# A change to a kernel

A Trainium2 kernel in raw Bass. Each change is traced through the code before it is run; then its result is given, and at the end why.

## The inputs

From the reference program:

~~~python
D_MODEL = 1024
BATCH = 1
SEQ = 512
DEPTH = 2
N_MEM = 256
EPS = 1e-6
POOL_WINDOWS = (2, 4, 8, 16)
POOL_MAX_W = max(POOL_WINDOWS)
POOL_GROUPS = len(POOL_WINDOWS)
POOL_WIDTH = D_MODEL // 2
POOL_GROUP_DIM = POOL_WIDTH // POOL_GROUPS
SGU_WIDTH = D_MODEL // 2
SGU_GROUPS = 4
SGU_GROUP_DIM = SGU_WIDTH // SGU_GROUPS
SGU_CHUNK = 128
EVEN_IN = POOL_WIDTH + 2 * SGU_WIDTH
DIL_HEADS = 8
DIL_HEAD_DIM = 64
DIL_WIDTH = DIL_HEADS * DIL_HEAD_DIM
DIL_PAIRS = ((128, 1), (512, 4), (2048, 16))
DIL_BLOCK = 128
ROPE_THETA = 500000.0
ROPE_DIM = DIL_HEAD_DIM // 4
RET_HEADS = 4
RET_HEAD_DIM = 128
RET_WIDTH = RET_HEADS * RET_HEAD_DIM
RET_CHUNK = 128
RET_THETA = 10000.0
ODD_SIZES = (DIL_WIDTH, DIL_WIDTH, DIL_WIDTH, RET_WIDTH, RET_WIDTH, RET_WIDTH, RET_WIDTH)
ODD_IN = sum(ODD_SIZES)
XATTN_HEADS = 4
XATTN_HEAD_DIM = D_MODEL // XATTN_HEADS
D_FF = -(-8 * D_MODEL // (3 * 256)) * 256
N_EVEN = (DEPTH + 1) // 2
N_ODD = DEPTH // 2
_drawn_inputs = setup_inputs
def setup_inputs(seed: int = 0) -> dict:
    key = jax.random.key(seed)
    ks = iter(jax.random.split(key, 32))
    f32 = jnp.float32
    def normal(shape, fan_in):
        return jax.random.normal(next(ks), shape, f32) * (fan_in ** -0.5)
    def gain(shape):
        return 1.0 + 0.02 * jax.random.normal(next(ks), shape, f32)
    return {
        "x": jax.random.normal(next(ks), (BATCH, SEQ, D_MODEL), f32),
        "mem": jax.random.normal(next(ks), (BATCH, N_MEM, D_MODEL), f32),
        "even_mix_norm": gain((N_EVEN, D_MODEL)),
        "even_w_in": normal((N_EVEN, D_MODEL, EVEN_IN), D_MODEL),
        "pool_w": normal((N_EVEN, POOL_GROUPS, POOL_GROUP_DIM, POOL_GROUP_DIM), POOL_GROUP_DIM),
        "pool_scale": gain((N_EVEN, POOL_WIDTH)),
        "sgu_norm": gain((N_EVEN, SGU_WIDTH)),
        "sgu_w": normal((N_EVEN, SGU_GROUPS, SGU_CHUNK, SGU_CHUNK), SGU_CHUNK),
        "sgu_b": gain((N_EVEN, SGU_GROUPS, SGU_CHUNK)),
        "even_w_out": normal((N_EVEN, POOL_WIDTH + SGU_WIDTH, D_MODEL), POOL_WIDTH + SGU_WIDTH),
        "odd_mix_norm": gain((N_ODD, D_MODEL)),
        "odd_w_in": normal((N_ODD, D_MODEL, ODD_IN), D_MODEL),
        "odd_w_out": normal((N_ODD, DIL_WIDTH + RET_WIDTH, D_MODEL), DIL_WIDTH + RET_WIDTH),
        "xattn_norm": gain((DEPTH, D_MODEL)),
        "mem_norm": gain((DEPTH, D_MODEL)),
        "xattn_wq": normal((DEPTH, D_MODEL, D_MODEL), D_MODEL),
        "xattn_wkv": normal((DEPTH, D_MODEL, 2 * D_MODEL), D_MODEL),
        "xattn_wo": normal((DEPTH, D_MODEL, D_MODEL), D_MODEL),
        "ffn_norm": gain((DEPTH, D_MODEL)),
        "ffn_w_gate_up": normal((DEPTH, D_MODEL, 2 * D_FF), D_MODEL),
        "ffn_w_down": normal((DEPTH, D_FF, D_MODEL), D_FF),
        "final_norm": gain((D_MODEL,)),
    }
def setup_inputs(seed=0):
    import zlib
    import numpy as np
    out = dict(_drawn_inputs(seed))
    spreads = {}
    factors = {'even_mix_norm': 3.057,
     'pool_scale': 4.463,
     'sgu_norm': 8.0,
     'sgu_b': 6.559,
     'odd_mix_norm': 4.555,
     'xattn_norm': 8.0,
     'mem_norm': 8.0,
     'ffn_norm': 3.24,
     'final_norm': 2.754}
    for name, (base, spread) in spreads.items():
        noise = np.random.default_rng([zlib.crc32(name.encode()), seed]).standard_normal(out[name].shape)
        drawn = base * np.exp(spread * noise) if base else spread * noise
        out[name] = __import__('jax').numpy.asarray(drawn.astype(out[name].dtype))
    for name, factor in factors.items():
        out[name] = (out[name] * factor).astype(out[name].dtype)
    return out
~~~

## The kernel

This version passes the check below. Parts that the changes do not touch are left out, as marked.

~~~python
from contextlib import ExitStack
import numpy as np
import concourse.bass as bass
from concourse import mybir
F32 = mybir.dt.float32
F32R = mybir.dt.float32r
ACT = mybir.ActivationFunctionType
ALU = mybir.AluOpType
AX = mybir.AxisListType
P = 128
D = 1024
S = 512
M = 256
KT = D // P
TT = S // P
MT = M // P
DFF = 2816
FT = DFF // P
EPS = 1e-6
LAYERS = 2
# ... lines 21 to 41 left out
A_K, A_XV, A_KV = 0, 8, 12
A_Q, A_XO, A_O, A_X = 0, 8, 16, 24
A_DN, A_F = 2 * FT, 2 * FT + KT
KV_ACC = (0, A_KV + A_MIX0 + A_X + A_F + B_MIX1)
# ... lines 46 to 54 stand in the diff
    def add(name, s):
        at[name] = len(who)
        who.extend(s)
    add("mem row", "v")
    add(("row", 0), "v")
    for layer in range(LAYERS):
        if layer:
            add(("mean", 3), "v")
            add(("row", 3), "v")
            add(("ds", 0), "v" * 8)
            for p in range(DIL_H // 2):
                add(("dt", 2 * p), "aaa")
                add(("dt", 2 * p + 1), "aaa")
                if p + 1 < DIL_H // 2:
                    add(("ds", p + 1), "v" * 8)
            for h in range(RET_H):
                add(("kt", h), "a")
            add(("rs", 0), "v")
            for h in range(RET_H):
                add(("kv", h), "v")
            for name, h in RET_ORDER:
                if name != "rv":
                    add((name, h), "v")
        add(("mean", 3 * layer + 1), "v")
        add(("row", 3 * layer + 1), "v")
        for name, h in X_ORDER:
# ... lines 81 to 90 stand in the diff
BLOCK = {0: (0, 512), 1: (512, 384), 3: (896, 128), 2: (1024, 256)}
ROWS = {0: (0, 128), 1: (128, 256), 2: (384, 384), 3: (768, 512)}
def program(nc, d):
    who, aux_at = aux_plan()
    with ExitStack() as ctx:
        def sem(name):
            return ctx.enter_context(nc.semaphore(name))
        def fixed(name, shape, dt=F32):
            return ctx.enter_context(nc.sbuf_tensor(name, shape, dt))
        base = (nc.sbuf_base + 31) // 32 * 32
        fixed("arena", [P, 130 * 256])
        def at(name, kib, shape, dt=F32):
            return nc.alloc_sbuf_tensor_at(name, shape, dt, offset=int(base + kib * 1024))
# ... lines 104 to 142 left out
        dp = at("dp", 72, [P, 2, 1280])
        inner = at("inner", 72, [P, RET_H, S])
        states = at("states", 82, [P, RET_H, 3 * P])
        dpt = at("dpt", 120, [P, 2, 1280])
# ... lines 147 to 153 stand in the diff
        w_lo = fixed("w_lo", [P, RING, UW], F32R)
        memT = fixed("memT", [P, KT, M])
        tmp = fixed("tmp", [P, 4, S])
        junk = tmp[:, 0:2, :].rearrange("p a b -> p (a b)")
        fin_g = memT[:, 0:KT // 2, :].rearrange("p a b -> p (a b)")
        warm = fixed("warm", [P, 1])
        warm_w = at("warm_w", 126, [P, P])
        sqsum = fixed("sqsum", [P, S])
        rstd_row = fixed("rstd_row", [P, S])
        rstd_mrow = fixed("rstd_mrow", [P, M])
        ident = fixed("ident", [P, P])
        vecs = fixed("vecs", [P, C_ALL])
        invcnt = fixed("invcnt", [P, 4, PAD])
        mean_w = fixed("mean_w", [P, 1])
# ... lines 168 to 171 left out
        var_e = fixed("var_e", [P, TT])
        var_m = fixed("var_m", [P, MT])
        var_v = fixed("var_v", [P, TT])
        rstd_tok = fixed("rstd_tok", [P, TT])
# ... lines 176 to 187 left out
        auxs = [ctx.enter_context(nc.psum_tensor(f"aux{i}", [P, 512], F32)) for i in range(4)]
# ... lines 189 to 193 left out
        acc_drained = sem("acc_drained")
        aux_done = sem("aux_done")
        aux_free_v = sem("aux_free_v")
# ... lines 197 to 212 left out
        sq_ready = sem("sq_ready")
        sq_added = sem("sq_added")
# ... lines 215 to 217 left out
        rstd_ready = sem("rstd_ready")
# ... lines 219 to 242 left out
        dve_step = sem("dve_step")
# ... lines 244 to 251 left out
        out_ready_v = sem("out_ready_v")
        out_ready_a = sem("out_ready_a")
        out_in = sem("out_in")
        def lin(c, i, k):
            return c if i is None else i * k + c
        def aux_free(eng, t):
            if t >= 4:
                w = who[t - 4]
                eng.wait_ge(aux_free_v if w == "v" else aux_free_a, who[:t - 3].count(w))
        def slot_free(eng, n, i=None):
            ends, count = used[n]
            eng.wait_ge(acc_done if ends else unit_used, lin(count, i, RING))
# ... lines 264 to 266 left out
        ROUND = {0: 1, 1: 3, 2: 4, 3: 5, 4: 6, 5: 7, 6: 8}
# ... lines 268 to 280 left out
        def freed_v(t):
            return who[:t + 1].count("v")
        def freed_a(t):
            return who[:t + 1].count("a")
        def half(e):
            return slice(e * (S // 2), (e + 1) * (S // 2))
        used, mid = [], [0]
        def rows_used(t, tiles, per=1):
# ... lines 289 to 300 left out
        for layer in range(LAYERS):
# ... lines 302 to 324 left out
        def _(sp):
            def mem_part(q):
                sp.dma_start(memT[:, 2 * q:2 * q + 2, :], d["mem_t"][:, 2 * q:2 * q + 2, :]).then_inc(mem_in[q], 16)
            sp.dma_start(memT[:, 0:2, :], d["mem_t"][:, 0:2, :]).then_inc(mem_in[0], 16)
            sp.dma_start(raw[:, 0, 0:UW // 2], d["weights"][0, :, 0:UW // 2]).then_inc(first_in, 16)
            sp.dma_start(raw[:, 0, UW // 2:UW], d["weights"][0, :, UW // 2:UW]).then_inc(raw_in[0], 16)
            for q in (2, 3):
                sp.dma_start(memT[:, 2 * q:2 * q + 2, :], d["mem_t"][:, 2 * q:2 * q + 2, :]).then_inc(mem_in[q], 16)
            for j in (1, 2):
                sp.dma_start(raw[:, j, :], d["weights"][j]).then_inc(raw_in[j], 16)
            sp.dma_start(mem_tok[:, :, :], mem_rows).then_inc(mem_tok_in, 16)
            sp.dma_start(raw[:, 3, :], d["weights"][3]).then_inc(raw_in[3], 16)
            with sp.Fori(1, UNITS // RING) as i:
                for j in range(RING):
# ... lines 339 to 348 stand in the diff
                if n >= UNITS:
                    return
                s = n % RING
# ... lines 352 to 354 left out
                act.activation(w_hi[:, s, :], raw[:, s, :], ACT.Copy).then_inc(hi_ready, 1)
            def residual(norm, j, gcol, t):
                act.wait_ge(acc_drained, t + 1)
                dst = sqsum[:, :] if j == 0 else tmp[:, j % 2, :]
                if j >= 3:
                    act.wait_ge(sq_added, (KT - 1) * (norm - 1) + j - 2)
                act.activation(dst, hT[:, j, :], ACT.Square).then_inc(sq_ready, 1)
                if gcol is not None:
                    act.activation(u_hi[:, j, :], hT[:, j, :], ACT.Copy, scale=vecs[:, gcol + j:gcol + j + 1])\
                        .then_inc(uhi_ready, 1)
            def mem_hi_part(layer, j):
                act.wait_ge(mem_in[j // 2], 16)
                act.activation(mem_hi[:, j, :], memT[:, j, :], ACT.Copy,
                               scale=vecs[:, C_MN + 8 * layer + j:C_MN + 8 * layer + j + 1]).then_inc(mhi_ready, 1)
            def kv_hi_parts(layer, n):
                for j in kv_split_due(n):
                    act.wait_ge(acc_drained, KV_ACC[layer] + j + 1)
                    act.activation(kv_tile(j, xk_hi, xv_hi), kv_tile(j, xk, xv), ACT.Copy).then_inc(kvhi_ready, 1)
            def y_hi_part(j, src, scale=1.0):
                act.activation(y_hi[:, j, :], src, ACT.Copy, scale=scale).then_inc(part_hi, 1)
            act.dma_start(vecs[:, :], d["vecs"]).then_inc(vecs_in, 16)
# ... lines 376 to 382 left out
            act.activation(w_hi[:, 0, 0:UW // 2], raw[:, 0, 0:UW // 2], ACT.Copy).then_inc(first_hi, 1)
# ... lines 384 to 386 left out
            act.activation(w_hi[:, 0, UW // 2:UW], raw[:, 0, UW // 2:UW], ACT.Copy).then_inc(hi_ready, 1)
# ... lines 388 to 391 left out
            act.dma_start(ident[:, :], d["ident"]).then_inc(ident_in, 16)
            act.wait_ge(mem_tok_in, 16)
            for t in range(MT):
                if t:
                    act.wait_ge(x_sq, t)
                act.activation(junk, mem_tok[:, t, :], ACT.Square, accum_out=ssq_m[:, t:t + 1]).then_inc(x_sq, 1)
            for j in range(KT):
                split(j + LEAD)
                if j < 4:
                    act.dma_start(hT[:, 2 * j:2 * j + 2, :], d["x_t"][:, 2 * j:2 * j + 2, :]).then_inc(x_in[j], 16)
# ... lines 402 to 420 left out
            for n in range(4):
                split(u0 + n + LEAD)
                for t in {0: (0, 1), 1: (2, 3)}.get(n, ()):
# ... lines 424 to 426 left out
                    act.activation(junk, x_tok[:, t, :], ACT.Square, accum_out=ssq[:, t:t + 1]).then_inc(x_sq, 1)
            for t in range(TT):
                act.wait_ge(acc_drained, a0 + A_V + t + 1)
# ... lines 430 to 435 left out
                act.activation(junk[:, 0:S], vn[:, t, :], ACT.Square, accum_out=ssq_v[:, t:t + 1]).then_inc(vsq, 1)
                split(u0 + t + 4 + LEAD)
            for g in range(4):
                split(u0 + g + 8 + LEAD)
                act.wait_ge(acc_drained, a0 + A_U + g + 1)
# ... lines 441 to 454 left out
            def cross_attention(layer):
# ... lines 456 to 464 left out
                def turned(h):
                    for k in range(MT):
                        t = aux_at["xt", layer, h] + k
                        act.wait_ge(aux_done, t + 1)
                        act.activation(xpt_hi[:, h % 2, k, :], auxs[t % 4][:, :], ACT.Copy).then_inc(pthi_ready, 1)
                def parts(h):
# ... lines 471 to 474 left out
                def q_hi_part(j):
                    act.wait_ge(acc_drained, a0 + A_Q + j + 1)
                    act.activation(y_hi[:, j, :], xq[:, j, :], ACT.Copy).then_inc(qhi_ready, 1)
# ... lines 478 to 497 left out
            def ffn(layer):
                u0, a0 = F_UNIT[layer], F_ACC[layer]
                pr0 = layer * FT
                if layer == LAYERS - 1:
                    act.dma_start(fin_g, d["final_g"]).then_inc(fin_in, 16)
                def group(g, i=None):
                    for e in range(2):
# ... lines 505 to 515 left out
                        act.wait_ge(acc_drained, lin(a0 + 2 * pair + 1, i, 4))
                        act.activation(tmp[:, e, :], tmp[:, e, :], ACT.Silu).then_inc(silu_ready, 1)
# ... lines 518 to 523 left out
                act.wait_ge(prod_ready, pr0 + FT)
                act.activation(act_hi[:, FT - 1, :], tmp[:, 3, :], ACT.Copy).then_inc(ahi_ready, 1)
                norm = 3 * layer + 3
                for j in range(KT):
# ... lines 528 to 541 stand in the diff
                act.dma_start(cs_d[:, :, :], d["cs_d"]).then_inc(c1_in, 16)
                act.dma_start(cs_r[:, :, :], d["cs_r"]).then_inc(c1_in, 16)
                act.dma_start(band[:, :], d["band"]).then_inc(c1_in, 16)
                act.dma_start(rdec[:, :, :], d["rdec"]).then_inc(c1_in, 16)
                act.dma_start(rcol[:, :, :], d["rcol"]).then_inc(c1_in, 16)
                def partners(r, t, far):
                    act.wait_ge(acc_drained, t + 1)
                    if r >= 2:
                        act.wait_ge(rot_ready, r - 1)
                    for q in range(0, P, far):
                        o = q + far if q // far % 2 == 0 else q - far
                        ins = act.activation(tmp[q:q + far, 2 + r % 2, :], tmp[o:o + far, r % 2, :], ACT.Copy)
                    ins.then_inc(shifted, 1)
                def dil_hi_part(r):
                    act.wait_ge(rot_ready, r + 1)
                    act.activation(dil_parts(r)[0][:, r % 4, :], turned_d[:, r % 3, :], ACT.Copy).then_inc(dhi_ready, 1)
# ... lines 558 to 564 left out
                def turned(h):
                    for e, (o, w) in enumerate(((0, 512), (512, 512), (1024, 256))):
                        t = aux_at["dt", h] + e
                        act.wait_ge(aux_done, t + 1)
                        act.activation(dpt[:, h % 2, o:o + w], auxs[t % 4][:, 0:w], ACT.Copy).then_inc(aux_free_a, 1)
                def keys_turned(h):
# ... lines 571 to 573 left out
                    act.wait_ge(aux_done, t + 1)
# ... lines 575 to 578 left out
                def side(place):
# ... lines 580 to 582 left out
                    else:
                        act.wait_ge(acc_drained, a0 + B_D + c + 1)
# ... lines 585 to 623 left out
                def head_scale(h):
# ... lines 625 to 630 left out
                    ins.then_inc(acc_drained, 1)
                head_scale(0)
                head_scale(1)
                for h in range(RET_H):
                    act.wait_ge(aux_free_v, freed_v(aux_at["rt", h]))
                    y_hi_part(4 + h, tmp[:, 2 + h % 2, :])
                    if h + 2 < RET_H:
                        head_scale(h + 2)
            out_phase(0, 1, MIX_UNIT[0] + U_OUT0, MIX_ACC[0] + A_OUT0, C_XN)
# ... lines 640 to 642 left out
            out_phase(1, 4, MIX_UNIT[1] + U_OUT1, MIX_ACC[1] + B_OUT1, C_XN + 8, with_mem=True)
            for n in range(U_KV):
                split(KV_UNIT[1] + n + LEAD)
                kv_hi_parts(1, n)
# ... lines 647 to 658 stand in the diff
            pool.memset(mean_w[:, :], 1.0 / D).then_inc(const_set, 1)
            pool.memset(mexp[:, :], -0.5).then_inc(const_set, 1)
            pool.memset(a_pad[:, :, 0:PAD], 0.0).then_inc(const_set, 1)
            pool.wait_ge(const_set, 4)
            def power(dst, src, n):
                pool.tensor_tensor(dst, src, mexp[:, 0:n], ALU.pow).then_inc(rstd_ready, 1)
            def norm_power(norm):
                pool.wait_ge(aux_free_v, freed_v(aux_at["mean", norm]))
                power(rstd_tok[:, :], var_e[:, :], TT)
            def add_squares(norm, tiles=KT):
                for j in range(1, tiles):
                    n = (KT - 1) * (norm - 1) + j
                    pool.wait_ge(sq_ready, 8 * (norm - 1) + j + 1)
                    if j > 1:
                        pool.wait_ge(sq_added, n - 1)
                    pool.tensor_tensor(sqsum[:, :], sqsum[:, :], tmp[:, j % 2, :], ALU.add).then_inc(sq_added, 1)
# ... lines 675 to 682 left out
            for g, win in enumerate(WINDOWS):
                pool.wait_ge(acc_drained, MIX_ACC[0] + A_A + g + 1)
# ... lines 685 to 691 left out
                while width < win:
                    last = 2 * width == win
                    if last and g >= 1:
                        pool.wait_ge(d_ready, g)
                    dst = wsum[:, 2 if last else buf, :]
# ... lines 697 to 706 left out
            for layer in range(LAYERS):
                if layer:
                    add_squares(3)
                    norm_power(3)
                    for r in range(16):
                        dst = rot_tile(r)
                        pool.wait_ge(rot_half, r + 1)
                        pool.tensor_tensor(dst, dst, tmp[:, 2 + r % 2, :], ALU.add).then_inc(rot_ready, 1)
# ... lines 715 to 722 left out
            for e in range(2):
                pool.wait_ge(aux_free_v, freed_v(aux_at["mean", 6, e]))
                power(rstd_tok[:, 2 * e:2 * e + 2], var_e[:, 2 * e:2 * e + 2], 2)
        @block.vector
        def _(dve):
            chain = [0]
            def step(ins):
                chain[0] += 1
                ins.then_inc(dve_step, 1)
                return chain[0]
# ... lines 733 to 746 left out
            def y_lo_part(j, src, count, ready, scale=None):
                dve.wait_ge(part_hi, count)
# ... lines 749 to 754 left out
            def mean_to_var(norm):
                t = aux_at["mean", norm]
                dve.wait_ge(aux_done, t + 1)
                n = step(dve.tensor_reduce(ssq[:, :], auxs[t % 4][:, :].rearrange("p (t f) -> p t f", t=TT), AX.X, ALU.add))
                dve.wait_ge(dve_step, n)
                dve.tensor_scalar(var_e[:, :], ssq[:, :], 1.0 / D, EPS, ALU.mult, ALU.add).then_inc(aux_free_v, 1)
            def make_row(norm):
                t = aux_at["row", norm]
                dve.wait_ge(aux_done, t + 1)
                dve.tensor_copy(rstd_row[:, :], auxs[t % 4][:, :]).then_inc(aux_free_v, 1)
                dve.wait_ge(aux_free_v, freed_v(t))
            def scaled(t, dst, sems=None, f=None):
# ... lines 767 to 769 left out
                else:
                    ins = dve.scalar_tensor_tensor(out=dst, in0=acc(t)[:, :], scalar=f, in1=rstd_row[:, :],
                                                   op0=ALU.mult, op1=ALU.mult)
                ins.then_inc(acc_drained, 1)
            def scaled_tok(t, dst, i):
                dve.wait_ge(acc_done, t + 1)
                dve.tensor_scalar(dst, acc(t)[:, :], rstd_tok[:, i:i + 1], None, ALU.mult).then_inc(acc_drained, 1)
            def mem_lo_part(layer, j):
                c = C_MN + 8 * layer + j
                dve.wait_ge(mhi_ready, 8 * layer + j + 1)
                dve.scalar_tensor_tensor(out=mem_lo[:, j, :], in0=memT[:, j, :], scalar=vecs[:, c:c + 1],
                                         in1=mem_hi[:, j, :].bitcast(F32), op0=ALU.mult, op1=ALU.subtract)\
                    .then_inc(mlo_ready, 1)
            def out_tile(j):
                k = aux_at["out"] + j
                if j == 0:
# ... lines 786 to 815 stand in the diff
                        split(u0 + per * j + e + LEAD)
                    if norm == 6 and j == KT - 1:
                        last_half(0)
                        last_half(1)
                        return
                    dve.wait_ge(acc_done, a0 + j + 1)
# ... lines 822 to 828 stand in the diff
                        mem_lo_part(layer, 2 * j + 1)
                if gcol is not None:
                    u_lo_part(norm, KT - 1, gcol)
            def kv_drain(layer, j):
                t = KV_ACC[layer] + j
                dve.wait_ge(acc_done, t + 1)
                if j < KT:
                    ins = dve.tensor_tensor(kv_tile(j, xk, xv), acc(t)[:, 0:M], rstd_mrow[:, :], ALU.mult)
                else:
                    m = (j - KT) % MT
                    ins = dve.tensor_scalar(kv_tile(j, xk, xv), acc(t)[:, :], rstd_m[:, m:m + 1], None, ALU.mult)
                ins.then_inc(acc_drained, 1)
# ... lines 841 to 860 left out
            dve.tensor_scalar(var_m[:, :], ssq_m[:, :], 1.0 / D, EPS, ALU.mult, ALU.add).then_inc(var_ready, 1)
            for j in range(KT):
                split(j + LEAD)
                if j == 2:
                    t = aux_at["mem row"]
                    dve.wait_ge(aux_done, t + 1)
                    dve.tensor_copy(rstd_mrow[:, :], auxs[t % 4][:, 0:M]).then_inc(aux_free_v, 1)
                    dve.wait_ge(aux_free_v, freed_v(t))
# ... lines 869 to 896 left out
            def pooled(g):
# ... lines 898 to 902 left out
                dve.wait_ge(dve_step, n1)
# ... lines 904 to 907 left out
            for g in range(4):
# ... lines 909 to 914 left out
                if g == 1:
                    dve.wait_ge(rstd_ready, 3)
                    for t in range(TT):
                        dve.scalar_tensor_tensor(out=vn[:, t, :], in0=vn[:, t, :], scalar=rstd_v[:, t:t + 1],
                                                 in1=sgu_g[:, :], op0=ALU.mult, op1=ALU.mult).then_inc(vn_ready, 1)
# ... lines 920 to 923 left out
            for g in range(4):
                t = a0 + A_POOL + g
                y_lo_part(g, acc(t)[:, :], g + 1, acc_drained, scale=vecs[:, C_PS + g:C_PS + g + 1])
            for g in range(4):
# ... lines 928 to 931 left out
                dve.tensor_tensor(tmp[:, g % 2, :].rearrange("p (n t) -> p n t", n=TT),
                                  acc(t)[:, :].rearrange("p (n t) -> p n t", n=TT),
                                  sgu_b[:, g:g + 1, :].broadcast_to([P, TT, P]), ALU.add).then_inc(acc_drained, 1)
                dve.wait_ge(acc_drained, t + 1)
                dve.wait_ge(ugelu, g + 1)
                dve.tensor_tensor(tmp[:, g % 2, :], tmp[:, g % 2, :], uu[:, g, :], ALU.mult).then_inc(y_full, 1)
# ... lines 938 to 941 left out
            def cross_attention(layer):
# ... lines 943 to 964 left out
                def turned(h):
# ... lines 966 to 985 left out
                def parts(h):
# ... lines 987 to 1056 left out
            def odd_mixer():
                a0, u0 = MIX_ACC[1], MIX_UNIT[1]
                def rotate(r):
                    dst = rot_tile(r)
# ... lines 1061 to 1230 left out
        def _(pe):
# ... lines 1232 to 1258 left out
            def cols_units(n0, t0, x_h, x_l, tiles, before=None, after=None):
                for q in range(4):
# ... lines 1261 to 1263 left out
                    for kk in range(2):
# ... lines 1265 to 1268 left out
                        for m in range(tiles):
                            if k == 0:
                                acc_free(t0 + m)
                            tok = slice(m * P, (m + 1) * P)
# ... lines 1273 to 1282 left out
            def mean(norm):
# ... lines 1284 to 1289 left out
            def row(norm):
# ... lines 1291 to 1319 left out
            for j in range(KT):
                rows_unit(u0 + j, a0 + A_K + j, mem_hi, mem_lo,
                          before=(lambda k: pe.wait_ge(mlo_ready, k + 1)) if j == 0 else None)
                if j == 2:
# ... lines 1324 to 1330 left out
                    ins.then_inc(aux_done, 1)
# ... lines 1332 to 1374 left out
            for j in range(3):
                out_unit(u0 + U_OUT0, a0 + A_OUT0, j, 0, KT // 2,
                         before=(lambda k: pe.wait_ge(acc_drained, a0 + A_POOL + k + 1)) if j == 0 else None)
            out_proj(u0 + U_OUT0, a0 + A_OUT0, lambda k: pe.wait_ge(y_ready, k - 3))
            def cross_attention(layer):
# ... lines 1380 to 1383 left out
                def scores(h):
                    pe.wait_ge(qlo_ready, KT * layer + 2 * h + 2)
                    for c in range(2):
                        t = aux_at["xs", layer, h] + c
                        aux_free(pe, t)
                        for e in range(2):
                            i = 2 * c + e
                            for k in range(2):
                                f, tok = 2 * h + k, slice(i * P, (i + 1) * P)
                                ins = three(auxs[t % 4][:, e * M:(e + 1) * M], y_hi[:, f, tok], y_lo[:, f, tok],
                                            xk_hi[:, f, :], xk_lo[:, f, :], k == 0, k == 1)
                        ins.then_inc(aux_done, 1)
                def turn(h):
                    pe.wait_ge(p_ready, (X_H + DIL_H) * layer + h + 1)
                    for k in range(MT):
# ... lines 1399 to 1403 left out
                        ins.then_inc(aux_done, 1)
                def values(h, halves=(0, 1)):
                    pe.wait_ge(aux_free_v, freed_v(aux_at["xt", layer, h] + 1))
# ... lines 1407 to 1433 left out
                for j in range(KT):
                    rows_unit(u0 + KT + j, a0 + A_O + j, y_hi, y_lo,
                              before=(lambda k: pe.wait_ge(acc_drained, a0 + A_XO + k + 1)) if j == 0 else None)
            def turn_out(j):
# ... lines 1438 to 1460 stand in the diff
                    t = F_ACC[1] + A_DN + KT - 1 + e
                    acc_free(t)
                    for q, kn in enumerate((8, 8, 6)):
                        n = UNITS - 3 + q
                        s = n % RING
                        if e == 0:
                            weights_in(n)
                        for k in range(8 * q, 8 * q + kn):
# ... lines 1469 to 1490 stand in the diff
                def group(g, i=None):
                    for e in range(4):
                        rows_unit(u0 + 4 * g + e, a0 + 4 * g + e, u_hi, u_lo, i,
# ... lines 1494 to 1500 left out
                for j in range(KT):
                    if layer == LAYERS - 1 and j == KT - 1:
                        last_tile()
                        return
                    for e, kn in enumerate((8, 8, 6)):
# ... lines 1506 to 1512 stand in the diff
                cols_units(u0 + U_DV, a0 + B_V, u_hi, u_lo, TT, before=u_in(3), after=stats_after(3))
                for j in range(8):
                    rows_unit(u0 + U_DQK + j, a0 + B_QK + j, u_hi, u_lo)
                def scores(p, rows):
                    pe.wait_ge(dlo_ready, 5 + p)
                    for i in rows:
                        tok, keys = slice(i * P, (i + 1) * P), slice(0, (i + 1) * P)
                        outs = [auxs[ds_tile(p, i, e) % 4][:, keys] for e in range(2)]
                        q = [slice(DH * e, DH * (e + 1)) for e in range(2)]
                        for e in range(2):
                            aux_free(pe, ds_tile(p, i, e))
                        for e in range(2):
                            pe.matmul(outs[e], tq_hi[q[e], p, tok], tk_hi[q[e], p, keys], start=True, stop=False)
                        for e in range(2):
                            pe.matmul(outs[e], tq_lo[q[e], p, tok], tk_hi[q[e], p, keys], start=False, stop=False)
                        for e in range(2):
                            pe.matmul(outs[e], tq_hi[q[e], p, tok], tk_lo[q[e], p, keys], start=False, stop=True)\
                                .then_inc(aux_done, 1)
                def turn(h):
                    pe.wait_ge(p_ready, X_H + h + 1)
                    for e, kts in enumerate(((0,), (1, 3), (2,))):
# ... lines 1534 to 1541 left out
                        ins.then_inc(aux_done, 1)
# ... lines 1543 to 1554 left out
                def ret_scores(h):
                    t = aux_at["rs", h]
                    aux_free(pe, t)
                    for n in range(TT):
                        tok = slice(n * P, (n + 1) * P)
                        ins = pe.matmul(auxs[t % 4][:, tok], tq[:, 4 + h, tok], tq[:, h, tok], start=True, stop=True)
                    ins.then_inc(aux_done, 1)
                def turn_keys(h):
                    t = aux_at["kt", h]
                    aux_free(pe, t)
                    for n in range(3):
                        tok = slice(n * P, (n + 1) * P)
                        ins = pe.transpose(auxs[t % 4][:, tok], tq[:, 4 + h, tok], ident[:, :])
                    ins.then_inc(aux_done, 1)
                def chunk_sums(h):
# ... lines 1570 to 1576 left out
                    ins.then_inc(aux_done, 1)
# ... lines 1578 to 1616 left out
                def ret_values(h):
                    t = a0 + B_R + h
                    acc_free(t)
                    pe.wait_ge(aux_free_v, freed_v(max(aux_at["rs", h], aux_at["kv", h])))
                    for n in range(TT):
                        tok = slice(n * P, (n + 1) * P)
# ... lines 1623 to 1628 left out
                def ret_turn(h):
                    t = aux_at["rt", h]
                    aux_free(pe, t)
                    pe.wait_ge(acc_drained, a0 + B_R + h + 1)
# ... lines 1633 to 1635 left out
                    ins.then_inc(aux_done, 1)
# ... lines 1637 to 1662 left out
def constants():
# ... lines 1664 to 1667 left out
    count = (past & (dist <= 128)).astype(int) + (past & (dist % 4 == 0)) + (past & (dist % 16 == 0))
    band = np.where(count > 0, np.log(np.maximum(count, 1)), NEG).astype(np.float32)
    tok = np.arange(P)
# ... lines 1671 to 1685 left out
def weight_units(w):
# ... lines 1687 to 1689 left out
    def cols(a):
# ... lines 1691 to 1701 left out
    for layer in range(LAYERS):
# ... lines 1703 to 1725 left out
def kernel(**inputs):
    import concourse.bacc as bacc
    from concourse.bass_utils import run_bass_kernel_spmd
    w = {k: np.asarray(v) for k, v in inputs.items()}
    def columns(v):
        return v.reshape(-1, P).T
    arrays = dict(constants())
    arrays["x"] = np.ascontiguousarray(w["x"])
    arrays["x_t"] = np.ascontiguousarray(w["x"][0].reshape(S, KT, P).transpose(2, 1, 0))
    arrays["mem_t"] = np.ascontiguousarray(w["mem"][0].reshape(M, KT, P).transpose(2, 1, 0))
# ... lines 1736 to 1742 stand in the diff
    arrays["sgu_b"] = np.ascontiguousarray(np.broadcast_to(w["sgu_b"][0].reshape(1, -1), (P, 4 * P)))
    arrays["sgu_g"] = np.ascontiguousarray(np.broadcast_to(w["sgu_norm"][0][None], (P, S)))
    arrays["final_g"] = np.ascontiguousarray(np.broadcast_to(w["final_norm"][None], (P, D)))
# ... lines 1746 to 1752 stand in the diff
~~~

## The check

Each version is built for the chip and then run in the instruction-level simulator with its race detector on. The run must end, and the outputs must be finite and agree with the reference within bounds. A version can fail by a data race, a semaphore race, a deadlock, NaN or inf, wrong values, a read of memory that it has not written, or a refusal by the build. The simulator fills memory that was never written with NaN and refuses most reads of bytes that still belong to an earlier tile.

## Change 1, to the kernel above

~~~diff
--- before.py
+++ after.py
@@ -46,9 +46,10 @@
 MIX_ACC = (A_KV, KV_ACC[1] - B_MIX1)
 X_ACC = (A_KV + A_MIX0, KV_ACC[1] + A_KV)
 F_ACC = tuple(a + A_X for a in X_ACC)
-C_EVEN, C_ODD, C_XN, C_FN, C_MN, C_PS, C_ALL = 0, 8, 16, 32, 48, 64, 68
+C_EVEN, C_ODD, C_XN, C_FN, C_MN, C_PS, C_FG, C_ALL = 0, 8, 16, 32, 48, 64, 68, 76
 RET_ORDER = (("rs", 1), ("rs", 2), ("rs", 3), ("rv", 0), ("rv", 1), ("rv", 2), ("rv", 3), ("rt", 0), ("rt", 1),
              ("rt", 2), ("rt", 3))
+TURNED = 5
 X_ORDER = (("xs", 0), ("xs", 1), ("xt", 0), ("xs", 2), ("xt", 1), ("xs", 3), ("xt", 2), ("xt", 3))
 def aux_plan():
     who, at = [], {}
@@ -81,10 +82,10 @@
             add((name, layer, h), "aa" if name == "xs" else "vv")
         add(("mean", 3 * layer + 2), "v")
         add(("row", 3 * layer + 2), "v")
-    add("out", "v" * 7)
+    add("out", "v" * TURNED)
     for e in range(2):
-        add(("last", e), "v")
         add(("mean", 6, e), "v")
+        add(("row", 6, e), "-")
     return who, at
 def pair_places(p):
     return [(3 * p + n, 4 * p + c) for n, c in enumerate((0, 2, 3))], 4 * p + 1
@@ -147,7 +148,9 @@
         k_tok = at("k_tok", 120, [P, RET_H, 3 * P])
         u_hi = at("u_hi", 88, [P, KT, S], F32R)
         u_lo = at("u_lo", 104, [P, KT, S], F32R)
-        y_tok = at("y_tok", 88, [P, TT, D])
+        out_f0 = at("out_f0", 88, [P, KT, S // 2])
+        out_f1 = at("out_f1", 96, [P, KT - TURNED, S // 2])
+        out_tok = at("out_tok", 100, [P, 2, TURNED * P])
         hT = fixed("hT", [P, KT, S])
         raw = fixed("raw", [P, RING, UW])
         w_hi = fixed("w_hi", [P, RING, UW], F32R)
@@ -339,10 +342,13 @@
                     sp.wait_ge(lo_ready, i * RING + (j - RING + 1))
                     sp.dma_start(raw[:, j, :], d["weights"][bass.ds(i * RING + j, 1)].rearrange("a p n -> p (a n)"))\
                         .then_inc(raw_in[j], 16)
-            for t in range(TT):
-                sp.wait_ge(out_ready_a if t % 2 else out_ready_v, t // 2 + 1)
-                sp.dma_start(d["out"][0, t * P:(t + 1) * P, :], y_tok[:, t, :]).then_inc(out_in, 16)
-            sp.wait_ge(out_in, 16 * TT)
+            parts = [(out_f0[:, 0:4, :], 1, 0), (out_f0[:, 4:8, :], 2, 4), (out_f1[:, 0:2, :], 3, 8), (out_f1[:, 2:3, :], 4, 10)]
+            for tiles, count, first in parts:
+                sp.wait_ge(out_ready_v, count)
+                n = tiles.shape[1] * (S // 2)
+                sp.dma_start(d["out"][:, first * (S // 2):first * (S // 2) + n].rearrange("p (j t) -> p j t", t=S // 2), tiles)\
+                    .then_inc(out_in, 16)
+            sp.wait_ge(out_in, 16 * 5)
         @block.scalar
         def _(act):
             def split(n, i=None):
@@ -528,14 +534,25 @@
                     for e in range(3):
                         split(u0 + F_DN + 3 * j + e + LEAD)
                     if layer == LAYERS - 1 and j == KT - 1:
-                        last_squares()
+                        for e in range(2):
+                            last_squares(e)
+                        last_scale()
                     else:
                         residual(norm, j, C_ODD if layer == 0 else None, a0 + A_DN + j)
-            def last_squares():
-                act.wait_ge(sq_added, (KT - 1) * 5 + KT - 3)
-                for e in range(2):
-                    act.wait_ge(acc_drained, F_ACC[1] + A_DN + KT + e)
-                    act.activation(tmp[:, 1, half(e)], hT[:, KT - 1, half(e)], ACT.Square).then_inc(sq_ready, 1)
+            def last_squares(e):
+                if e == 0:
+                    act.wait_ge(sq_added, (KT - 1) * 5 + KT - 3)
+                act.wait_ge(acc_drained, F_ACC[1] + A_DN + KT + e)
+                act.activation(tmp[:, 1, half(e)], hT[:, KT - 1, half(e)], ACT.Square).then_inc(sq_ready, 1)
+            def last_scale():
+                act.wait_ge(aux_free_v, freed_v(aux_at["out"] + TURNED - 1))
+                act.wait_ge(rstd_ready, ROUND[6] + 2)
+                for t in range(2):
+                    act.activation(out_tok[:, t, :], out_tok[:, t, :], ACT.Copy, scale=rstd_tok[:, 2 + t:3 + t])\
+                        .then_inc(out_ready_a, 1)
+                act.wait_ge(out_ready_a, 2)
+                act.dma_start(d["out"][:, 11 * (S // 2):].rearrange("p (t f) -> p t f", t=2), out_tok[:, :, :])\
+                    .then_inc(out_in, 16)
             def odd_mixer():
                 a0, u0 = MIX_ACC[1], MIX_UNIT[1]
                 act.wait_ge(acc_done, a0)
@@ -647,12 +664,6 @@
             kv_hi_parts(1, U_KV)
             cross_attention(1)
             ffn(1)
-            for e in range(2):
-                act.wait_ge(aux_free_v, freed_v(aux_at["mean", 6, e]))
-                act.wait_ge(rstd_ready, ROUND[6] + 1 + e)
-                t = 2 * e + 1
-                act.activation(y_tok[:, t, :], y_tok[:, t, :], ACT.Copy, scale=rstd_tok[:, t:t + 1])\
-                    .then_inc(out_ready_a, 1)
         @block.gpsimd
         def _(pool):
             pool.memset(warm_w[:, :], 0.0).then_inc(const_set, 1)
@@ -786,30 +797,27 @@
                     dve.wait_ge(fin_in, 16)
                 w = slice(j * P, (j + 1) * P)
                 dve.wait_ge(aux_done, k + 1)
-                dve.tensor_tensor(y_tok[:, :, w], auxs[k % 4][:, :].rearrange("p (t f) -> p t f", t=TT),
-                                  fin_g[:, w].rearrange("p (a f) -> p a f", a=1).broadcast_to([P, TT, P]),
+                dve.tensor_tensor(out_tok[:, :, w], auxs[k % 4][:, 0:S // 2].rearrange("p (t f) -> p t f", t=2),
+                                  fin_g[:, w].rearrange("p (a f) -> p a f", a=1).broadcast_to([P, 2, P]),
                                   ALU.mult).then_inc(aux_free_v, 1)
             def last_half(e):
                 t = F_ACC[1] + A_DN + KT - 1 + e
                 dve.wait_ge(acc_done, t + 1)
                 dve.tensor_tensor(hT[:, KT - 1, half(e)], hT[:, KT - 1, half(e)], acc(t)[:, 0:S // 2], ALU.add)\
                     .then_inc(acc_drained, 1)
-                if e == 0:
-                    out_tile(KT - 2)
-                k, w = aux_at["last", e], slice((KT - 1) * P, KT * P)
-                dve.wait_ge(aux_done, k + 1)
-                dve.tensor_tensor(y_tok[:, 2 * e:2 * e + 2, w], auxs[k % 4][:, 0:S // 2].rearrange("p (t f) -> p t f", t=2),
-                                  fin_g[:, w].rearrange("p (a f) -> p a f", a=1).broadcast_to([P, 2, P]),
-                                  ALU.mult).then_inc(aux_free_v, 1)
                 k = aux_at["mean", 6, e]
                 dve.wait_ge(aux_done, k + 1)
-                n = step(dve.tensor_scalar(var_m[:, :], auxs[k % 4][:, 0:2], EPS, None, ALU.add))
-                dve.wait_ge(dve_step, n)
-                dve.tensor_tensor(var_e[:, 2 * e:2 * e + 2], var_m[:, :], auxs[k % 4][:, 2:4], ALU.add)\
-                    .then_inc(aux_free_v, 1)
-                dve.wait_ge(rstd_ready, ROUND[6] + 1 + e)
-                dve.tensor_scalar(y_tok[:, 2 * e, :], y_tok[:, 2 * e, :], rstd_tok[:, 2 * e:2 * e + 1], None, ALU.mult)\
-                    .then_inc(out_ready_v, 1)
+                dve.tensor_scalar(var_e[:, 2 * e:2 * e + 2], auxs[k % 4][:, 0:2], EPS, None, ALU.add).then_inc(aux_free_v, 1)
+                k = aux_at["row", 6, e]
+                dve.wait_ge(aux_done, k + 1)
+                dve.wait_ge(acc_drained, F_ACC[1] + A_DN + KT + e)
+                tiles = range(TURNED, KT) if e else range(KT)
+                for j in tiles:
+                    dst = out_f1[:, j - TURNED, :] if e else out_f0[:, j, :]
+                    ins = dve.scalar_tensor_tensor(out=dst, in0=hT[:, j, half(e)], scalar=vecs[:, C_FG + j:C_FG + j + 1],
+                                                   in1=auxs[k % 4][:, 0:S // 2], op0=ALU.mult, op1=ALU.mult)
+                    if j in ((TURNED + 1, KT - 1) if e else (3, KT - 1)):
+                        ins.then_inc(out_ready_v, 1)
             def residual_phase(layer, norm, a0, u0, per, gcol, with_mem=False):
                 for j in range(KT):
                     for e in range(per):
@@ -822,7 +830,7 @@
                     dve.tensor_tensor(hT[:, j, :], hT[:, j, :], acc(a0 + j)[:, :], ALU.add).then_inc(acc_drained, 1)
                     if gcol is not None and j:
                         u_lo_part(norm, j - 1, gcol)
-                    if norm == 6 and j:
+                    if norm == 6 and 0 < j <= TURNED:
                         out_tile(j - 1)
                     if with_mem and j < KT // 2:
                         mem_lo_part(layer, 2 * j)
@@ -1438,23 +1446,24 @@
                 k = aux_at["out"] + j
                 aux_free(pe, k)
                 pe.wait_ge(acc_drained, F_ACC[1] + A_DN + j + 1)
-                for t in range(TT):
-                    ins = pe.transpose(auxs[k % 4][:, t * P:(t + 1) * P], hT[:, j, t * P:(t + 1) * P], ident[:, :])
+                for t in range(2):
+                    tok = slice((2 + t) * P, (3 + t) * P)
+                    ins = pe.transpose(auxs[k % 4][:, t * P:(t + 1) * P], hT[:, j, tok], ident[:, :])
                 ins.then_inc(aux_done, 1)
-            def last_sum(e, cols, squares):
+            def last_sum(e, first, squares):
                 k = aux_at["mean", 6, e]
                 for i in range(2):
                     tok = slice((2 * e + i) * P, (2 * e + i + 1) * P)
-                    ins = pe.matmul(auxs[k % 4][:, cols + i:cols + i + 1], squares[:, tok], mean_w[:, :],
-                                    start=True, stop=True)
+                    ins = pe.matmul(auxs[k % 4][:, i:i + 1], squares[:, tok], mean_w[:, :], start=first and i == 0,
+                                    stop=not first and i == 1)
                 return ins
-            def last_turn(e):
-                k = aux_at["last", e]
+            def last_row(e):
+                k = aux_at["row", 6, e]
                 aux_free(pe, k)
-                pe.wait_ge(acc_drained, F_ACC[1] + A_DN + KT + e)
+                pe.wait_ge(rstd_ready, ROUND[6] + 1 + e)
                 for i in range(2):
-                    tok = slice((2 * e + i) * P, (2 * e + i + 1) * P)
-                    ins = pe.transpose(auxs[k % 4][:, i * P:(i + 1) * P], hT[:, KT - 1, tok], ident[:, :])
+                    ins = pe.transpose(auxs[k % 4][:, i * P:(i + 1) * P],
+                                       rstd_tok[:, 2 * e + i:2 * e + i + 1].broadcast_to([P, P]), ident[:, :])
                 ins.then_inc(aux_done, 1)
             def last_tile():
                 for e in range(2):
@@ -1469,22 +1478,20 @@
                             w = slice((k - 8 * q) * P, (k - 8 * q + 1) * P)
                             ins = three(accs[t % 4][:, 0:S // 2], w_hi[:, s, w], w_lo[:, s, w],
                                         act_hi[:, k, half(e)], act_lo[:, k, half(e)], k == 0, k == FT - 1)
-                        if e == 0 and q == 0:
-                            turn_out(KT - 2)
                         if e == 1 and q == 0:
-                            last_turn(0)
                             aux_free(pe, aux_at["mean", 6, 0])
                             pe.wait_ge(sq_added, (KT - 1) * 5 + KT - 2)
-                            last_sum(0, 0, sqsum)
+                            last_sum(0, True, sqsum)
                             pe.wait_ge(sq_ready, 8 * 5 + KT)
-                            last_sum(0, 2, tmp[:, 1, :]).then_inc(aux_done, 1)
+                            last_sum(0, False, tmp[:, 1, :]).then_inc(aux_done, 1)
                         if e == 1 and q == 1:
+                            last_row(0)
                             aux_free(pe, aux_at["mean", 6, 1])
-                            last_sum(1, 0, sqsum)
+                            last_sum(1, True, sqsum)
                     ins.then_inc(acc_done, 1)
-                last_turn(1)
                 pe.wait_ge(sq_ready, 8 * 5 + KT + 1)
-                last_sum(1, 2, tmp[:, 1, :]).then_inc(aux_done, 1)
+                last_sum(1, False, tmp[:, 1, :]).then_inc(aux_done, 1)
+                last_row(1)
             def ffn(layer):
                 norm = 3 * layer + 2
                 u0, a0 = F_UNIT[layer], F_ACC[layer]
@@ -1506,7 +1513,7 @@
                         rows_unit(u0 + F_DN + 3 * j + e, a0 + A_DN + j, act_hi, act_lo, k0=8 * e, kn=kn,
                                   last=(e == 2),
                                   before=(lambda k: pe.wait_ge(act_ready, FT * layer + k + 1)) if j == 0 else None)
-                    if layer == LAYERS - 1 and j:
+                    if layer == LAYERS - 1 and 0 < j <= TURNED:
                         turn_out(j - 1)
             def odd_mixer():
                 a0, u0 = MIX_ACC[1], MIX_UNIT[1]
@@ -1736,7 +1743,7 @@
     arrays["mem"] = np.ascontiguousarray(w["mem"])
     arrays["weights"] = weight_units(w)
     arrays["vecs"] = np.ascontiguousarray(np.concatenate(
-        [columns(w[k]) for k in ("even_mix_norm", "odd_mix_norm", "xattn_norm", "ffn_norm", "mem_norm", "pool_scale")],
+        [columns(w[k]) for k in ("even_mix_norm", "odd_mix_norm", "xattn_norm", "ffn_norm", "mem_norm", "pool_scale", "final_norm")],
         axis=1))
     arrays["ws_t"] = np.ascontiguousarray(w["sgu_w"][0].transpose(2, 0, 1))
     arrays["pool_w"] = np.ascontiguousarray(w["pool_w"][0].transpose(1, 0, 2))
@@ -1746,7 +1753,14 @@
     nc = bacc.Bacc("TRN2", target_bir_lowering=False, num_devices=1, dynamic_dma_scratch_size=1024)
     named = {f"in_{k}": a for k, a in arrays.items()}
     d = {k: nc.dram_tensor(f"in_{k}", a.shape, F32, kind="ExternalInput").ap() for k, a in arrays.items()}
-    d["out"] = nc.dram_tensor("out_h", (1, S, D), F32, kind="ExternalOutput").ap()
+    d["out"] = nc.dram_tensor("out_h", (P, TT * D), F32, kind="ExternalOutput").ap()
     program(nc, d)
     r = run_bass_kernel_spmd(nc, [named], core_ids=[0])
-    return r.results[0]["out_h"]
+    parts, half, turned = r.results[0]["out_h"], S // 2, TURNED * P
+    out = np.empty((1, S, D), np.float32)
+    out[0, 0:half] = parts[:, 0:KT * half].reshape(P, KT, half).transpose(2, 1, 0).reshape(half, D)
+    out[0, half:, turned:] = parts[:, KT * half:(2 * KT - TURNED) * half].reshape(P, KT - TURNED, half)\
+        .transpose(2, 1, 0).reshape(half, D - turned)
+    out[0, half:, 0:turned] = parts[:, (2 * KT - TURNED) * half:].reshape(P, 2, turned).transpose(1, 0, 2)\
+        .reshape(half, turned)
+    return out
~~~

### Trace

1. The diff in order.
- Constants: `C_FG` = 68, `C_ALL` = 76, `TURNED = 5`.
- Aux plan: "out" shrinks from 7 slots to 5; ("last", e) goes; ("row", 6, e) arrives with the mark "-".
- Buffers: `y_tok` (88..104 KiB) becomes `out_f0` (88..96), `out_f1` (96..99) and `out_tok` (100..105).
- SP: four stores gated by `out_ready_v`; a total of 80 on `out_in`.
- ACT: `last_squares(e)` is split, `last_scale` is new with its own store, and the scaling tail is removed.
- DVE: `out_tile` works on two token tiles; `last_half` uses a row in PSUM.
- PE: `turn_out` does two transposes; `last_sum` accumulates in place; `last_row` replaces `last_turn`.
- Host: vecs gains final_norm, out is `(P, TT * D)`, and the result is reassembled.

2. Aux numbering. Let k be the slot of "out". Then out = k..k+4, mean0 = k+5, row0 = k+6, mean1 = k+7, row1 = k+8. `aux_free` looks at `who[t - 4]`: for k+5..k+8 that is k+1..k+4, all "v". Does a "-" slot ever become the t-4 of another? No, since the last slot is k+8. Modulo 4 the banks are k+1, k+2, k+3 and k, all different, so no late slot reuses a bank that DVE is still reading.

3. `aux_done` must rise in plan order. PE issues `turn_out(0..4)` after down tiles 1..5 (`0 < j <= TURNED`). Mean0's increment comes at e=1, q=0; `last_row(0)`'s at e=1, q=1. `last_sum(1, True)` has no increment. After the loop mean1 increments, then `last_row(1)`. This is k+5, k+6, k+7, k+8, which matches `dve.wait_ge(aux_done, k + 1)` for each. Increments on TensorE fire in program order, since the Trainium skill (PSUM) has matmuls start and complete in that order.

4. `aux_free_v` counts. DVE runs `out_tile(0..4)` at j = 1..5, five increments, then one in `last_half(0)` and one in `last_half(1)`. `freed_v` of mean0 is base+6 and of mean1 base+7, because "-" is not counted. Pool's two waits in the `mean, 6, e` loop therefore meet the right increments. ACT's wait for `freed_v(aux_at["out"] + 4)` is base+5, met by the fifth `out_tile`.

5. Is there a cycle at the tail? The chain for e=0:
- PE finishes the first half and increments `acc_done`.
- DVE adds into hT and `acc_drained` rises to F_ACC[1]+A_DN+8.
- ACT squares it: `sq_ready` was 40+7 = 47 and becomes 48. PE waits for `8 * 5 + KT` = 48 and issues mean0.
- DVE writes `var_e[:, 0:2]`, Pool raises `rstd_ready` to 9 (`ROUND[6]` = 8), and PE at q=1 passes `last_row(0)`.

DVE then waits for row0, and PE needs nothing from DVE for that. PE goes on to q=2, which needs no new weights, as `weights_in(n)` is under e == 0. For e=1, `sq_ready` 49 depends on DVE's second add, after its eight output tiles; PE waits for it only after `acc_done` of the second half. ACT reaches `last_scale` only after both squares. No cycle appears.

6. Accumulation bits. `last_sum(0, True, sqsum)` has start on i=0: column 0 is overwritten and the bank's bits are cleared. Column 1 comes with start False; is it added onto stale transpose data? The Trainium skill (PSUM) says `first_mm` clears the bits of the whole 2 KiB bank over the written quadrants, and a later matmul overwrites where the bit is clear. Output spans 128 partitions, so all four quadrants clear. Column 1 overwrites; the two `tmp` matmuls then add to columns 0 and 1. For mean1, the matmuls between the two halves go to `accs` and to row0's bank, not k+3. The final stop lands on the last matmul. DVE reads only `[:, 0:2]`, both written.

7. Squares. `sq_added` is 35+6 = 41 before `sqsum` is read; that is tiles 0..6. Tile 7 comes from `tmp[:, 1, :]`. ACT's overwrite of that buffer waits for 40, which is the add of j=5, its last reader. The second half of `tmp` is disjoint from the half PE reads for mean0. Pool's `add_squares` call for norm 6 is in lines left out; the 41 wait stood in the passing code.

8. Do `out_tok`'s bytes 104..105 KiB, which `y_tok` never used, hit live data? They are `u_lo[:, 0, 0:256]`. `u_lo` is read by PE in the gate/up units; the first `out_tile` waits for `aux_done` of `turn_out(0)`, issued behind all those and behind down tile 1. So the reads have completed. `dpt` and `k_tok` start at 120. Other aliases are in lines left out, but `u_lo` itself owned these bytes during gate/up. `out_f0` and `out_f1` lie inside the old `y_tok` area, over `u_hi`, behind the same edge.

9. DVE's output operation: in0 hT in SBUF, scalar `vecs[:, C_FG + j]`, in1 in PSUM, one PSUM tensor only, which the Trainium skill (PSUM) allows. hT tiles were written by DVE itself; `dve.wait_ge(acc_drained, F_ACC[1] + A_DN + KT + e)` covers those earlier adds, closing the same-engine hazard. `vecs` columns: 8+8+16+16+16+4 = 68, then 8 for final_norm; the array is 76 wide, as `C_ALL`. ACT loads it whole, and DVE's earlier reads of `vecs` follow that load through `mhi_ready`. Growth is 32 bytes per partition; the total cannot be formed.

10. Row content. `last_row` transposes `rstd_tok[:, 2e+i]` broadcast along the free axis, so each partition holds rstd by token in columns i*128.., matching `half(e)`. Pool's second `power` writes columns 2:4 while PE reads 0:2, disjoint. PE's wait for 9+e orders its read.

11. Stores. `out_ready_v` rises at e=0, j=3 and 7, then e=1, j=6 and 7: counts 1..4. SP stores `out_f0` 0:4, 4:8, `out_f1` 0:2, 2:3 at those counts. Are tiles 0..2 done when tile 3 increments? VectorE is strict FIFO by the skill, and the increment fires on completion, so they precede it. Offsets are 0, 1024, 2048, 2560, ending at 2816 = 11*256; `out_tok` takes 1280 more, ending at 4096. The `out_in` wait is for 80, the full sum of five stores, so no partial count can satisfy it. ACT waits for `out_ready_a` 2 before its store, so its own scaling has landed.

12. Values. `out_tok` holds tokens 256..511 of features 0..639, multiplied by `fin_g` and scaled with `rstd_tok[:, 2 + t]`. `turn_out` reads tokens `(2 + t) * P`, so they agree. The host transposes (p, j, t) to (t, j, p), feature j*128+p, and rows of the third part are t*128+p. All 512×1024 cells are filled once.

13. Weighing. No fault was met. The riskiest new accesses are the reuse of `u_lo`'s first KiB, closed by `dve.wait_ge(aux_done, k + 1)` in `out_tile`, and the split accumulation of mean1, closed by `start=first and i == 0`. What remains is the builder's view of a broadcast transpose operand and the unseen allocation total. The forecast is that the version passes.

Verdict before the run: it passes the check (chance of passing: 87 in 100).

### Result

The version passed the check.

## Why change 1 passed

A near version deadlocked:

~~~text
DeadlockException: Deadlock detected!
simulate(): machine quiescent with 12 timeline(s) still parked — deadlock:
  The program has branches, so an instruction said to be still to come may never run.
  Core 0: PL is stuck at I-1864 (TensorTensor, kernel.py:675): aux_free_v (Sem110) is 79 and must be >= 80. Everything found on this core that adds to it has run; DVE I-3606 (TensorScalarPtr, kernel.py:810) is the last in program order.
  Core 0: ACT is stuck at I-1649 (Activation, kernel.py:551): rstd_ready (Sem138) is 9 and must be >= 10. PL I-1864 (TensorTensor, kernel.py:675) would add 1, but PL is stuck at it.
[cut]
~~~

From that version to this one:

~~~diff
--- before.py
+++ after.py
@@ -86,5 +86,5 @@
     for e in range(2):
         add(("mean", 6, e), "v")
-        add(("row", 6, e), "v")
+        add(("row", 6, e), "-")
     return who, at
 def pair_places(p):
~~~

The easiest place to break was the aux plan, because `freed_v(t)` counts "v" marks in `who`, not real increments of `aux_free_v`. `last_half` adds to `aux_free_v` once per half, when it writes `var_e`. It reads the ("row", 6, e) slot without adding anything. The line `add(("row", 6, e), "-")` keeps that slot out of the count.

Pool's wait `pool.wait_ge(aux_free_v, freed_v(aux_at["mean", 6, e]))` for e = 1 then asks for the base plus 7: five `out_tile` increments and two from the halves.

The near version marked the slot "v". The row of half 0 comes before the mean of half 1 in the plan, so the wait rose to the base plus 8. The message shows it: `aux_free_v` "is 79 and must be >= 80", with everything that adds to it already run. Seven increments and a value of 79 put the base at 72.

Pool was stuck there, so its second `power` never raised `rstd_ready` from 9 to 10. ACT was parked on that value, which `ROUND[6] + 2` in `last_scale` asks for. The rule comes from the code and the message: a slot counted as freed must have an increment.

The trace in hindsight. The forecast was right. Step 4 decided it: "because "-" is not counted" is the line that the near version's message tests, and base+6 and base+7 recount to 78 and 79.

Step 6 is false in one detail. It says that for mean1 "the matmuls between the two halves go to `accs` and to row0's bank". `last_row(0)` is issued before `last_sum(1, True)`, so only `accs` matmuls lie between; the conclusion stands.

Step 7 rested partly on lines left out, the `add_squares` call for norm 6. Step 8 left other aliases open, and steps 9 and 13 the allocation total. Step 13 also left open the broadcast transpose operand. The pass settles these doubts for the build and the simulator; a chip was not run. Step 13 did not rank the "-" mark among the riskiest places.

To carry over. When a change adds a slot to a plan from which wait counts are computed, check that each slot marked as freed by an engine has an increment on that engine. Recount every later wait that spans the new slot.
